# A change to a kernel

A Trainium2 kernel in Tile for eight cores. Each change is traced through the code before it is run; then its result is given, and at the end why.

## The inputs

From the reference program:

~~~python
D_MODEL = 1024
BATCH = 1
SEQ = 256
DEPTH = 2
CHUNK = 64
Q_BLOCK = 128
SPARSE_Q_BLOCK = 64
TOKEN_BLOCK = 128
D_MIX = D_MODEL
DIFF_WIDTH = D_MIX // 2
DSA_WIDTH = D_MIX - DIFF_WIDTH
DIFF_HEAD_DIM = 64
DIFF_V_DIM = 2 * DIFF_HEAD_DIM
DIFF_HEADS = DIFF_WIDTH // DIFF_V_DIM
DSA_HEAD_DIM = 64
DSA_HEADS = DSA_WIDTH // DSA_HEAD_DIM
IDX_HEADS = 4
IDX_DIM = 64
IDX_TOPK_MAX = 256
DIFF_QK_COLS = DIFF_HEADS * 2 * DIFF_HEAD_DIM
DIFF_V_COLS = DIFF_HEADS * DIFF_V_DIM
DSA_COLS = DSA_HEADS * DSA_HEAD_DIM
IDX_Q_COLS = IDX_HEADS * IDX_DIM
IN_WIDTHS = (DIFF_QK_COLS, DIFF_QK_COLS, DIFF_V_COLS, DSA_COLS, DSA_COLS, DSA_COLS, IDX_Q_COLS, IDX_DIM, IDX_HEADS)
V_SEGMENTS = (2, 5)
IN_COLS = sum(IN_WIDTHS)
PEER_HEADS = 8
PEER_N_KEYS = 128
PEER_N_EXPERTS = PEER_N_KEYS * PEER_N_KEYS
PEER_QUERY_DIM = 256
PEER_HALF_DIM = PEER_QUERY_DIM // 2
PEER_TOPK = 16
PLE_DIM = 256
LN_EPS = 1e-5
DEEPNORM_ALPHA = (2 * DEPTH) ** 0.25
DEEPNORM_BETA = (8 * DEPTH) ** -0.25
~~~

The reference program's inputs, by name, type and shape, before any split over the cores:

~~~text
x: bfloat16 [1, 256, 1024]
p: bfloat16 [2, 1, 256, 256]
ln_in_g: bfloat16 [1024]
ln_in_b: bfloat16 [1024]
w_in: bfloat16 [2, 1024, 3396]
w_out: bfloat16 [2, 1024, 1024]
diff_lambda: bfloat16 [2, 4, 64]
diff_subln_g: bfloat16 [2, 128]
ln1_g: bfloat16 [2, 1024]
ln1_b: bfloat16 [2, 1024]
peer_wq: bfloat16 [2, 1024, 2048]
peer_subkeys: bfloat16 [2, 8, 2, 128, 128]
peer_u: bfloat16 [2, 16384, 1024]
peer_v: bfloat16 [2, 16384, 1024]
ple_wg: bfloat16 [2, 1024, 1024]
ple_bg: bfloat16 [2, 1024]
ple_wp: bfloat16 [2, 256, 1024]
ln2_g: bfloat16 [2, 1024]
ln2_b: bfloat16 [2, 1024]
~~~

## The kernel

This version passes the check below. Parts that the changes do not touch are left out, as marked.

~~~python
import math
from concourse import mybir
import concourse.bass as bass
from concourse.masks import make_identity
BF = mybir.dt.bfloat16
F32 = mybir.dt.float32
U32 = mybir.dt.uint32
ALU = mybir.AluOpType
ACT = mybir.ActivationFunctionType
AX = mybir.AxisListType
RG = [list(range(8))]
ALL8 = ("core_a", "core_b", "hbm")
# ... lines 13 to 16 left out
I32 = mybir.dt.int32
BLOCKS = ((0, 2, 16), (2, 3, 5), (5, 11, 2))
NC_ = 69
FBASE = 130000.0
FRES = 2048.0
FMIN = -31.7
def input_shard_spec():
    return {
        "x": (None, ALL8, None),
        "p": (None, None, ALL8, None),
        "peer_wq": (None, None, ALL8),
        "peer_subkeys": (None, ALL8, None, None, None),
        "peer_u": (None, ALL8, None),
        "peer_v": (None, ALL8, None),
    }
def kernel(tc, ins, outs):
# ... lines 33 to 39 stand in the diff
        with tc.manual_schedule(engines={E.PE, E.DVE, E.Activation, E.SP}):
            _body(tc, nc, ins, outs[0], pid, cp, wp, sp, ap, psA, psT, psB)
def _body(tc, nc, ins, out, pid, cp, wp, sp, ap, psA, psT, psB):
    grp = pid // 2
    half = pid % 2
    V, S, P, T = nc.vector, nc.scalar, nc.gpsimd, nc.tensor
    SYNC = mybir.DependencyInfo(mybir.DependencyClass.Sync, mybir.DependencyReason.DATA)
    def after(load, inst):
# ... lines 48 to 65 stand in the diff
        d = nc.sync.dma_start(out=dst, in_=src)
        if paced is not None:
            after(d, paced)
    def feed(n, paced=None):
        for _ in range(n):
            if queue:
                queue.pop(0)(paced)
    def lazy(key, mk):
        if key not in W:
            W[key] = mk()
        return W[key]
    def q_w(l):
        src = ins["w_in"][l]
        def mk():
            return wp.tile([128, 8, 1092], BF, name="w_in_sb", tag="w")
        def idx(paced):
            t = lazy(("w", l), mk)
            bulk(t, t[:, :, 768:1092], src[:, 3072:3396].rearrange("(k p) c -> p k c", p=128), paced)
        queue.append(idx)
        for s in (0, 1, 3, 4, 2, 5):
            def seg(paced, s=s):
                t = lazy(("w", l), mk)
                bulk(t, t[:, :, s * 128:(s + 1) * 128],
                     src[:, bass.ds(grp * 128 + s * 512, 128)].rearrange("(k p) c -> p k c", p=128), paced)
            queue.append(seg)
    def q_mat(key, name, l, tag):
        src = ins[name][l].rearrange("(k p) c -> p k c", p=128)
        for k in range(8):
            def one(paced, k=k):
                t = lazy((key, l), lambda: wp.tile([128, 8, 1024], BF, name=key + "_sb", tag=tag))
                bulk(t, t[:, k, :], src[:, k, :], paced)
            queue.append(one)
    def q_wq(l):
        src = ins["peer_wq"][l].rearrange("(k p) c -> p k c", p=128)
        for k in range(2):
            def one(paced, k=k):
                t = lazy(("wq", l), lambda: wp.tile([128, 8, 256], BF, name="wq_sb"))
                bulk(t, t[:, k * 4:k * 4 + 4, :], src[:, k * 4:k * 4 + 4, :], paced)
            queue.append(one)
    def q_wp(l):
        src = ins["ple_wp"][l].rearrange("(k p) c -> p k c", p=128)
        def one(paced):
            t = lazy(("wp", l), lambda: wp.tile([128, 2, 1024], BF, name="wp_sb"))
            bulk(t, t[:], src, paced)
        queue.append(one)
    def q_v(l):
        src = ins["peer_v"][l].rearrange("(i j) d -> j i d", j=128)
        for i in range(16):
            def one(paced, i=i):
                t = lazy(("v", l), lambda: wp.tile([128, 16, 1024], BF, name="v_sb", tag="v"))
                bulk(t, t[:, i, :], src[:, i, :], paced)
            queue.append(one)
    uraw = {0: [], 1: []}
    def q_u(l, i0, i1):
        src = ins["peer_u"][l].rearrange("(i j) d -> j i d", j=128)
        for i in range(i0, i1):
            def one(paced, i=i):
                t = sp.tile([128, 1024], BF, name="u_raw")
                uraw[l].append(t)
                bulk(t, t[:], src[:, i, :], paced)
# ... lines 126 to 140 stand in the diff
    identf = cp.tile([32, 32], F32, name="identf")
    make_identity(nc, identf[:])
    epst = cp.tile([128, 1], F32, name="epst")
# ... lines 144 to 149 stand in the diff
    mv = cp.tile([32, 2], F32, name="mv")
    V.bn_aggr(mv[:], bst[:])
    rl0 = cp.tile([32, 1], F32, name="rl0")
# ... lines 153 to 175 stand in the diff
            n = cc.remote_dma_broadcast_einops(dst, src, remote_sem=recv, repeat=pat)
            cc.wait_inc(recv, n, acquire=[dst])
    def alltoall(dst, src, pat):
        with tc.collective(replica_groups=RG, shared_outs=[dst], sems=1) as cc:
# ... lines 180 to 268 stand in the diff
            for k in range(8):
                T.matmul(ps[:, a, :], lhsT=onesb[:], rhs=src[:, k, :], start=(k == 0), stop=(k == 7))
        mean = ap.tile([128, 32], F32, name="ln_mean")
        V.tensor_copy(mean[:], ps[:, 0, :])
        nm2 = ap.tile([128, 32], F32, name="ln_nm2")
        V.scalar_tensor_tensor(nm2[:], mean[:], -1.0, mean[:], op0=ALU.mult, op1=ALU.mult)
        var = ap.tile([128, 32], F32, name="ln_var")
        V.tensor_add(var[:], nm2[:], ps[:, 1, :])
        lg = ap.tile([128, 32], F32, name="ln_lg")
        S.activation(lg[:], var[:], ACT.Ln, bias=epst[:])
        rstd = ap.tile([128, 32], F32, name="ln_rstd")
        S.activation(rstd[:], lg[:], ACT.Exp, scale=-0.5)
        xc = ap.tile([128, 8, 32], F32, name="ln_xc", tag="ln_xc")
        V.tensor_sub(xc[:], x32[:], mean[:].unsqueeze(1).to_broadcast([128, 8, 32]))
        xg = ap.tile([128, 8, 32], F32, name="ln_xg", tag="ln_xg")
        V.tensor_mul(xg[:], xc[:], bc_t(gcol))
        xn = ap.tile([128, 8, 32], F32, name="ln_xn", tag="ln_xn")
        hb = ap.tile([128, 8, 32], BF, name="ln_hb")
        for h in range(2):
            hs = slice(h * 4, h * 4 + 4)
            V.tensor_mul(xn[:, hs], xg[:, hs], rstd[:].unsqueeze(1).to_broadcast([128, 4, 32]))
        for h in range(2):
# ... lines 291 to 297 stand in the diff
    def units(l, n, eng):
        for _ in range(n):
            i = ucount[l]
            if i >= 16:
                return
            if l not in UT:
                UT[l] = wp.tile([128, 16, 8, 128], BF, name="UT", tag="UT")
            while not uraw[l]:
                feed(1)
            ucount[l] += 1
            u = uraw[l].pop(0)
            tp = psT.tile([128, 8, 128], BF, name="tp")
            for k in range(8):
                T.transpose(tp[:, k, :], u[:, k * 128:(k + 1) * 128], ident[:])
            if eng == "S":
                S.copy(UT[l][:, i], tp[:])
            else:
# ... lines 315 to 323 stand in the diff
        V.tensor_copy(hN[:].rearrange("p k (r t) -> p r k t", r=8), hT[:])
        def projT(c0, n, q, wt=None):
            ps = psA.tile([128, n], F32, name="mm")
            for k in range(8):
                lw = w[:, k, c0:c0 + 128] if wt is None else wt[:, k, :]
                T.matmul(ps[:], lhsT=lw, rhs=hq[:, k, :] if q else hT[:, :, k, :], start=(k == 0), stop=(k == 7))
            return ps
        ikp = projT(0, 256, False, wik)
        ikT = ap.tile([128, 256], BF, name="ikT")
        S.copy(ikT[:], ikp[:])
        for a in range(2):
            ps = projT(768 + a * 128, 128, True)
            V.tensor_copy(qz[0:64, a * 2, :], ps[0:64, :])
            S.copy(qz[64:128, a * 2 + 1, :], ps[64:128, :])
        iwp = psA.tile([128, 4], F32, name="mm")
        for k in range(8):
            T.matmul(iwp[:], lhsT=hq[:, k, :], rhs=w[:, k, 1088:1092], start=(k == 0), stop=(k == 7))
        iw = ap.tile([128, 4], F32, name="iw")
        V.tensor_copy(iw[:], iwp[:])
        acc = ap.tile([128, 256], F32, name="iacc", tag="iacc")
        rls = []
        for a in range(2):
            dp = psB.tile([128, 2, 256], F32, name="pb")
            for b in range(2):
                T.matmul(dp[:, b, :], lhsT=qz[:, a * 2 + b, :], rhs=ikT[:], start=True, stop=True)
# ... lines 349 to 354 stand in the diff
                V.scalar_tensor_tensor(acc[:], rls[a][:, b, :], iw[:, a * 2 + b:a * 2 + b + 1], prev[:], op0=ALU.mult, op1=ALU.add)
                prev = acc
        m8 = ap.tile([128, 8, 8], F32, name="im8")
        def topk_max(r):
            return V.max(m8[:, r, :], acc[:])
        def topk_rep(r):
            return V.match_replace(acc[:], m8[:, r, :], acc[:], SENT)
        ps = projT(0, 128, True)
        S.mul(qz[0:64, 4, :], ps[0:64, :], 0.125)
        S.mul(qz[64:128, 5, :], ps[64:128, :], 0.125)
# ... lines 365 to 370 stand in the diff
            T.matmul(dsp[:, m, :], lhsT=ident[:], rhs=biasd[:], start=False, stop=True)
        topk_max(0)
        topk_rep(0)
        feed(5, topk_max(1))
        dmx = ap.tile([128, 2], F32, name="dmx")
        V.tensor_reduce(dmx[:, 0:1], dsp[:, 0, :], axis=AX.X, op=ALU.max, negate=True)
# ... lines 377 to 382 stand in the diff
        ps = projT(512, 256, False)
        skTt = ap.tile([128, 256], BF, name="skTt")
        S.copy(skTt[:], ps[:])
        dpe = ap.tile([128, 2, 256], BF, name="dpe")
# ... lines 387 to 392 stand in the diff
            for c, c0 in ((0, 256), (1, 640)):
                for k in range(8):
                    T.matmul(ps[:, c, :], lhsT=hN[:, k, tk * 128:(tk + 1) * 128], rhs=w[:, k, c0:c0 + 128], start=(k == 0), stop=(k == 7))
            S.copy(vv[:, tk, :], ps[:].rearrange("p a b -> p (a b)"))
        topk_rep(2)
        topk_max(3)
        drc = ap.tile([128, 2], F32, name="drc")
        V.reciprocal(drc[:], dsm[:])
        topk_rep(3)
        dc1 = ap.tile([128, 1], F32, name="dc1")
# ... lines 403 to 415 stand in the diff
        ssps = []
        for m in range(2):
            ssp = psB.tile([128, 256], F32, name="pb")
            T.matmul(ssp[:], lhsT=qz[:, 6 + m, :], rhs=skTt[:], start=True, stop=False)
            T.matmul(ssp[:], lhsT=ident[:], rhs=(biass if m == 0 else biasd)[:], start=False, stop=False)
            ssps.append(ssp)
        units(l, 2, "S")
        tp = psT.tile([128, 2, 128], BF, name="tp")
        for k in range(2):
            T.transpose(tp[:, k, :], wd[:, k * 128:(k + 1) * 128], ident[:])
        wdT = ap.tile([128, 2, 128], BF, name="dfwT")
        S.copy(wdT[:], tp[:])
        ops = psA.tile([128, 128], F32, name="mm")
        for k in range(2):
            T.matmul(ops[:], lhsT=wdT[:, k, :], rhs=vv[:, k, 0:128], start=(k == 0), stop=(k == 1))
        osq = ap.tile([128, 128], F32, name="osq")
        oss = ap.tile([128, 1], F32, name="oss")
        S.activation(osq[:], ops[:], ACT.Square, accum_out=oss[:])
        olg = ap.tile([128, 1], F32, name="olg")
        S.activation(olg[:], oss[:], ACT.Ln, scale=1.0 / 128.0, bias=epst[:])
        orr = ap.tile([128, 1], F32, name="orr")
        S.activation(orr[:], olg[:], ACT.Exp, scale=-0.5)
        on = ap.tile([128, 128], BF, name="on")
        S.mul(on[:], ops[:], orr[:, 0:1])
# ... lines 440 to 446 stand in the diff
        spe = ap.tile([128, 2, 256], BF, name="spe")
        spn = ap.tile([128, 2, 256], BF, name="spn")
        spT = ap.tile([128, 4, 128], BF, name="spT")
        osp = psA.tile([128, 128], F32, name="mm")
        tpo = psT.tile([128, 128], BF, name="tp")
        T.transpose(tpo[:], on[:], ident[:])
        for m in range(2):
            T.matmul(ssps[m][:], lhsT=ident[:], rhs=selm[:], start=False, stop=True)
        S.mul(mx[:, 0:4, 0, :], tpo[:].rearrange("p (s t) -> p s t", s=4), gsub[:, l, 0:1])
        for m in range(2):
            V.tensor_reduce(smx[:, m:m + 1], ssps[m][:], axis=AX.X, op=ALU.max, negate=True)
            S.activation(spe[:, m, :], ssps[m][:], ACT.Exp, bias=smx[:, m:m + 1], accum_out=ssm[:, m:m + 1])
        S.mul(mx[:, 4:8, 0, :], tpo[:].rearrange("p (s t) -> p s t", s=4), gsub[:, l, 1:2])
        for m in range(2):
            V.reciprocal(src_[:, m:m + 1], ssm[:, m:m + 1])
            V.tensor_scalar(spn[:, m, :], spe[:, m, :], src_[:, m:m + 1], None, op0=ALU.mult)
        for m in range(2):
            tp = psT.tile([128, 2, 128], BF, name="tp")
            for k in range(2):
                T.transpose(tp[:, k, :], spn[:, m, k * 128:(k + 1) * 128], ident[:])
            if m == 0:
                S.copy(spT[:, 0:2, :], tp[:])
            else:
                V.tensor_copy(spT[:, 2:4, :], tp[:])
        for m in range(2):
            for k in range(2):
                T.matmul(osp[m * 64:(m + 1) * 64, :], lhsT=vv[:, k, 128 + m * 64:128 + (m + 1) * 64], rhs=spT[:, m * 2 + k, :], start=(k == 0), stop=(k == 1))
        S.mul(mx[:, 0:4, 1, :], osp[:].rearrange("p (s t) -> p s t", s=4), cnhalf[:, 0:1])
# ... lines 475 to 481 stand in the diff
        units(l, 1, "S")
        mxT = ap.tile([128, 4, 64], BF, name="mxT")
        V.tensor_add(mxT[:], mr[:, :, 0, :], mr[:, :, 1, :])
        wo = W[("wo", l)]
        xb = ap.tile([128, 8, 32], BF, name="ln_xb")
        sq = ap.tile([128, 8, 32], BF, name="ln_sq")
        x32 = ap.tile([128, 8, 32], F32, name="ln_x32", tag="ln_st")
        wps = []
        for h in range(2):
            ps = psB.tile([128, 4, 32], F32, name="pb")
            for dt in range(4):
                for k in range(8):
                    T.matmul(ps[:, dt, :], lhsT=wo[:, k, (h * 4 + dt) * 128:(h * 4 + dt + 1) * 128],
                             rhs=mxT[:, k % 4, (k // 4) * 32:(k // 4) * 32 + 32], start=(k == 0), stop=(k == 7))
            wps.append(ps)
        for h in range(2):
            hs = slice(h * 4, h * 4 + 4)
            V.scalar_tensor_tensor(xb[:, hs], h32[:, hs], ALPHA, wps[h][:], op0=ALU.mult, op1=ALU.add)
            S.activation(sq[:, hs], xb[:, hs], ACT.Square)
        for h in range(2):
            hs = slice(h * 4, h * 4 + 4)
            x32_i = V.scalar_tensor_tensor(x32[:, hs], h32[:, hs], ALPHA, wps[h][:], op0=ALU.mult, op1=ALU.add)
        feed(2, x32_i)
        h1b, h132, h1b_i = ln_T(xb, sq, x32, voff["ln1_g"] + l * 8, voff["ln1_b"] + l * 8)
        S.preload_act_table_set("gelu_and_others")
        units(l, 1, "S")
        h1T = gather_h(h1b, "h1T", "R2")
        feed(16 - ucount[l] - len(uraw[l]), h1b_i)
        q_v(l)
        feed(3, h1b_i)
        units(l, 1, "V")
        units(l, 1, "S")
        units(l, 1, "V")
        wq = W[("wq", l)]
        qT = ap.tile([128, 2, 256], BF, name="pqT")
        sw = ap.tile([128, 2, 2, 128], I32, name="psw", tag="psw")
# ... lines 518 to 520 left out
        def q_mm(ps, c, ks):
            for k in ks:
                T.matmul(ps[:], lhsT=wq[:, k, c * 128:(c + 1) * 128], rhs=h1T[:, :, k, :], start=(k == 0), stop=(k == 7))
        def s_mm(c):
            ps = psA.tile([128, 2, 128], F32, name="mm")
            for tt in range(2):
                T.matmul(ps[:, tt, :], lhsT=qT[:, c, tt * 128:(tt + 1) * 128], rhs=skT[:, l * 2 + c, :], start=True, stop=True)
            return ps
        def s_top(c, ps):
            V.scalar_tensor_tensor(sw[:, c], ps[:].bitcast(I32), -128,
                                   ioki[:].unsqueeze(1).to_broadcast([128, 2, 128]), op0=ALU.bitwise_and, op1=ALU.bitwise_or)
# ... lines 532 to 537 left out
        qp0 = psA.tile([128, 256], F32, name="mm")
        q_mm(qp0, 0, range(8))
        qt_i = V.tensor_copy(qT[:, 0, :], qp0[:])
        feed(4, qt_i)
        qp1 = psA.tile([128, 256], F32, name="mm")
        q_mm(qp1, 1, range(5))
        sp0 = s_mm(0)
        q_mm(qp1, 1, range(5, 8))
        S.copy(qT[:, 1, :], qp1[:])
        s_top(0, sp0)
        sp1 = s_mm(1)
        units(l, 16, "S")
        gel = ap.tile([128, 16, 256], BF, name="gel")
        UTl = UT[l]
        def first_half(i2s):
            for i2 in i2s:
                ps = psB.tile([128, 2, 256], F32, name="pb")
                for b in range(2):
# ... lines 556 to 562 stand in the diff
        jj = ap.tile([128, 2, 16], I32, name="pjj")
        tii = V.tensor_scalar(ii[:], tvi[:, 0], 127, 7, op0=ALU.bitwise_and, op1=ALU.logical_shift_left)
        feed(4, tii)
        V.tensor_scalar(jj[:], tvi[:, 1], 127, None, op0=ALU.bitwise_and)
        tvv = tv[:].rearrange("p c t k -> p (c t) k")
        dv = ap.tile([128, 4, 16], F32, name="pdv")
        V.tensor_sub(dv[:], tvv, tvv[:, :, 0:1].to_broadcast([128, 4, 16]))
        dq = ap.tile([128, 2, 2, 16], F32, name="pdq")
        V.tensor_scalar(dq[:].rearrange("p c t k -> p (c t) k"), dv[:], FMIN, FRES, op0=ALU.max, op1=ALU.mult)
        cf = ap.tile([128, 2, NC_], F32, name="pcf")
        cpay = ap.tile([128, 2, NC_], U32, name="pcp")
        o = 0
        for a0, na, nb in BLOCKS:
            for dst, x0, x1 in ((cf, dq[:, 0], dq[:, 1]), (cpay, ii[:], jj[:])):
                V.tensor_tensor(dst[:, :, o:o + na * nb].rearrange("p t (a b) -> p t a b", a=na),
                                x0[:, :, a0:a0 + na].unsqueeze(3).to_broadcast([128, 2, na, nb]),
                                x1[:, :, 0:nb].unsqueeze(2).to_broadcast([128, 2, na, nb]), ALU.add)
            o += na * nb
        ck = ap.tile([128, 2, NC_], U32, name="pck")
        V.tensor_scalar(ck[:], cf[:], FBASE, None, op0=ALU.add)
# ... lines 583 to 597 left out
        S.activation(gth[:], dec[:, 2], ACT.Tanh, scale=0.5 / FRES, bias=tbias[:])
        V.tensor_scalar(dec[:, 0], bi, 7, 127, op0=ALU.logical_shift_right, op1=ALU.bitwise_and)
        V.tensor_scalar(dec[:, 1], bi, 127, None, op0=ALU.bitwise_and)
        pk = ap.tile([128, 2, 3, 16], BF, name="pk")
        V.tensor_copy(pk[:, :, 0:2, :], dec[:, 0:2].rearrange("p c t k -> p t c k"))
        gd = ap.tile([128, 2, 16], F32, name="gd")
        V.tensor_scalar(gd[:], gth[:], -1.0, 1.0, op0=ALU.mult, op1=ALU.add)
        gdr = ap.tile([128, 2, 16], F32, name="gdr")
        V.reciprocal(gdr[:], gd[:])
        ge = ap.tile([128, 2, 16], F32, name="ge")
        V.scalar_tensor_tensor(ge[:].rearrange("p t k -> p (t k)"), gth[:].rearrange("p t k -> p (t k)"), 1.0,
                               gdr[:].rearrange("p t k -> p (t k)"), op0=ALU.add, op1=ALU.mult)
        gs = ap.tile([128, 2], F32, name="gs")
# ... lines 611 to 616 stand in the diff
        feed(5, pk_i)
        q_wp(l)
        q_mat("wg", "ple_wg", l, "wo")
        first_half(range(4, 6))
        pkb = ap.tile([128, 6, 8, 16], BF, name="pkb")
        V.tensor_copy(pkb[:].rearrange("p c r k -> p r c k"), pka[:].rearrange("p r t c k -> p r (t c) k"))
        rp = psA.tile([128, 3, 32], F32, name="mm")
        for c in range(3):
            for tt in range(2):
                T.matmul(rp[:, c, :], lhsT=pkb[:, tt * 3 + c].rearrange("p r k -> p (r k)"), rhs=sel[:, tt, :], start=(tt == 0), stop=(tt == 1))
# ... lines 627 to 633 stand in the diff
                q = hh * 2 + q2
                ts = slice(q * 8, q * 8 + 8)
                V.tensor_tensor(oh2[:, q, 1], iotar[:], rt[:, 0, ts].unsqueeze(1).to_broadcast([128, 128, 8]), ALU.is_equal)
                V.tensor_mul(oh2[:, q, 1], oh2[:, q, 1], rt[:, 2, ts].unsqueeze(1).to_broadcast([128, 128, 8]))
                V.tensor_tensor(oh2[:, q, 0], iotar[:], rt[:, 1, ts].unsqueeze(1).to_broadcast([128, 128, 8]), ALU.is_equal)
                if q < 2:
                    first_half(range(6 + q, 7 + q))
                for q3 in range(2):
                    ps = psA.tile([128, 4, 128], F32, name="mm")
# ... lines 643 to 652 stand in the diff
                isl = slice(q * 8, q * 8 + 8)
                V.tensor_mul(grvs[hh][:, :, isl, :], grvs[hh][:, :, isl, :], g5[:, :, isl, hh, :])
        po = ap.tile([128, 2, 8, 8, 16], BF, name="po", tag="R1")
        pr = ap.tile([128, 2, 8, 8, 16], BF, name="pr", tag="R2")
        rb = ap.tile([128, 8, 32], BF, name="rb")
        r32 = ap.tile([128, 8, 32], F32, name="r32")
        vsb, wpp = W[("v", l)], W[("wp", l)]
        if l == 0:
            q_w(1)
            q_u(1, 0, 5)
        def resid(hh):
            ps = psA.tile([128, 8, 16], F32, name="mm")
            for r in range(8):
                T.matmul(ps[:].rearrange("p k t -> p (k t)"), lhsT=ident[:], rhs=pr[:, hh, r].rearrange("p k t -> p (k t)"), start=(r == 0), stop=(r == 7))
            ts = slice(hh * 16, hh * 16 + 16)
# ... lines 668 to 673 stand in the diff
                for i in range(16):
                    T.matmul(ps[:], lhsT=vsb[:, i, dt * 128:(dt + 1) * 128], rhs=grvs[hh][:, :, i, :], start=(i == 0), stop=(i == 15))
# ... lines 676 to 682 stand in the diff
        for dt in range(8):
            for k in range(2):
# ... lines 685 to 690 stand in the diff
        feed(9, rb_i)
        wg = W[("wg", l)]
        gps = []
        for h in range(2):
            ps = psB.tile([128, 4, 32], F32, name="pb")
            for d4 in range(4):
                dt = h * 4 + d4
                T.matmul(ps[:, d4, :], lhsT=bgr[0:1, l, dt * 128:(dt + 1) * 128], rhs=ones1[:], start=True, stop=False)
                for k in range(8):
                    T.matmul(ps[:, d4, :], lhsT=wg[:, k, dt * 128:(dt + 1) * 128], rhs=rb[:, k, :], start=False, stop=(k == 7))
            gps.append(ps)
        gt = ap.tile([128, 8, 32], F32, name="gt", tag="ln_xg")
        gm = ap.tile([128, 8, 32], F32, name="gm", tag="ln_xn")
        xb = ap.tile([128, 8, 32], BF, name="ln_xb")
        sq = ap.tile([128, 8, 32], BF, name="ln_sq")
        x32 = ap.tile([128, 8, 32], F32, name="ln_x32", tag="ln_st")
        hs = [slice(0, 4), slice(4, 8)]
        for h in range(2):
            S.activation(gt[:, hs[h]], gps[h][:], ACT.Tanh, scale=0.5)
        S.preload_act_table_set("natural_log_exp_and_others")
        for h in range(2):
            V.scalar_tensor_tensor(gm[:, hs[h]], gt[:, hs[h]], 1.0, pph[:, hs[h]], op0=ALU.add, op1=ALU.mult)
            V.tensor_add(xb[:, hs[h]], gm[:, hs[h]], r32[:, hs[h]])
        for h in range(2):
            V.tensor_mul(sq[:, hs[h]], xb[:, hs[h]], xb[:, hs[h]])
        V.tensor_add(x32[:], gm[:], r32[:])
        hb, h32, hb_i = ln_T(xb, sq, x32, voff["ln2_g"] + l * 8, voff["ln2_b"] + l * 8)
# ... lines 718 to 725 stand in the diff
    fps = psT.tile([32, 8, 128], BF, name="tp")
    for k in range(8):
        T.transpose(fps[:, k, :], hb[:, k, :], ident[:])
    fo = ap.tile([32, 1024], BF, name="fo")
    V.tensor_copy(fo[:, 0:512], fps[:, 0:4].rearrange("p k d -> p (k d)"))
    S.copy(fo[:, 512:1024], fps[:, 4:8].rearrange("p k d -> p (k d)"))
    fa = wp.tile([32, 8, 1024], BF, name="fa", tag="v")
    allgather(fa[:], fo[:], "R p f -> S p R f")
    nc.sync.dma_start(out=out[0].rearrange("(r t) d -> t r d", r=8), in_=fa[:])
~~~

## The check

Each version is built for the chip and then run in the instruction-level simulator with its race detector on. The run must end, and the outputs must be finite and agree with the reference within bounds. A version can fail by a data race, a semaphore race, a deadlock, NaN or inf, wrong values, a read of memory that it has not written, or a refusal by the build. The simulator fills memory that was never written with NaN and refuses most reads of bytes that still belong to an earlier tile. Tile gives a tile its slot at its first write; tiles of one tag take their slots in the order in which the code first writes them, while other ready work may be reordered; a deadlock over slots is found when the kernel is built.

## Change 1, to the kernel above

~~~diff
--- before.py
+++ after.py
@@ -33,7 +33,7 @@
     nc = tc.nc
     E = mybir.EngineType
     with tc.sbuf_pool(name="const", bufs=1) as cp, tc.sbuf_pool(name="wts", bufs=1) as wp, \
-            tc.sbuf_pool(name="stage", bufs=2) as sp, tc.sbuf_pool(name="act", bufs=1) as ap, \
+            tc.sbuf_pool(name="stage", bufs=6) as sp, tc.sbuf_pool(name="act", bufs=1) as ap, \
             tc.psum_pool(name="psA", bufs=4) as psA, tc.psum_pool(name="psT", bufs=2) as psT, \
             tc.psum_pool(name="psB", bufs=2) as psB:
         pid = nc.partition_id()
@@ -48,18 +48,12 @@
         tc.add_manual_dep(load.ins, inst.ins.name, SYNC, reason="paced load")
     xs = ap.tile([32, 1024], BF, name="xs", tag="ln_st")
     nc.sync.dma_start(out=xs[:], in_=ins["x"][0])
-    voff = {}
+    S.preload_act_table_set("natural_log_exp_and_others")
+    vrow0 = cp.tile([16, 128], BF, name="vrow0")
     for i, nm in enumerate(("ln_in_g", "ln_in_b")):
-        voff[nm] = i * 8
-    for i, nm in enumerate(("ln1_g", "ln1_b", "ln2_g", "ln2_b")):
-        voff[nm] = 16 + i * 16
-    voff["sub"] = 80
-    vrow = cp.tile([82, 128], BF, name="vrow")
-    for nm in ("ln_in_g", "ln_in_b"):
-        S.dma_start(out=vrow[voff[nm]:voff[nm] + 8, :], in_=ins[nm].rearrange("(k p) -> k p", p=128))
-    for nm in ("ln1_g", "ln1_b", "ln2_g", "ln2_b"):
-        S.dma_start(out=vrow[voff[nm]:voff[nm] + 16, :], in_=ins[nm].rearrange("l (k p) -> (l k) p", p=128))
-    S.dma_start(out=vrow[80:82, :], in_=ins["diff_subln_g"][:, :])
+        S.dma_start(out=vrow0[i * 8:i * 8 + 8, :], in_=ins[nm].rearrange("(k p) -> k p", p=128))
+    voff = {nm: i * 16 for i, nm in enumerate(("ln1_g", "ln1_b", "ln2_g", "ln2_b"))}
+    voff["sub"] = 64
     queue = []
     W = {}
     def bulk(tile, dst, src, paced):
@@ -126,15 +120,6 @@
             queue.append(one)
     q_w(0)
     feed(1)
-    lamv = cp.tile([128, 512], BF, name="lamv")
-    S.dma_start(out=lamv[:], in_=ins["diff_lambda"].rearrange("l a d -> (l a d)").unsqueeze(0).to_broadcast([128, 512]))
-    skr = cp.tile([128, 4, 128], BF, name="skr")
-    S.dma_start(out=skr[:], in_=ins["peer_subkeys"].rearrange("l h c k d -> k (l h c) d"))
-    prow = cp.tile([32, 2, 256], BF, name="prow")
-    S.dma_start(out=prow[:], in_=ins["p"].rearrange("l b t d -> t (l b) d"))
-    bgr = cp.tile([1, 2, 1024], BF, name="bgr")
-    S.dma_start(out=bgr[:], in_=ins["ple_bg"].rearrange("l d -> (l d)").unsqueeze(0))
-    S.preload_act_table_set("natural_log_exp_and_others")
     feed(2)
     ident = cp.tile([128, 128], BF, name="ident")
     make_identity(nc, ident[:])
@@ -144,6 +129,26 @@
     P.memset(epst[:], EPS)
     tbias = cp.tile([128, 1], F32, name="tbias")
     P.memset(tbias[:], -0.5 * FBASE / FRES)
+    tab = cp.tile([128, 8, 4], F32, name="tab")
+    for c in range(8):
+        P.memset(tab[:, c, 0:1], float(128 * (c % 2)))
+        P.memset(tab[:, c, 1:2], -(2.0 ** (-2 * (c // 2) - 2)))
+        P.memset(tab[:, c, 2:3], float(c * 32))
+        P.memset(tab[:, c, 3:4], float(c % 2))
+    core = cp.tile([128, 1, 4], F32, name="core")
+    ios = ap.tile([128, 256], F32, name="ios", tag="iacc")
+    P.iota(ios[:], pattern=[[1, 256]], base=0, channel_multiplier=0, allow_small_or_imprecise_dtypes=True)
+    iop = ap.tile([128, 256], F32, name="iop", tag="ln_xc")
+    P.iota(iop[:], pattern=[[1, 256]], base=0, channel_multiplier=-1, allow_small_or_imprecise_dtypes=True)
+    qz = cp.tile([128, 8, 128], BF, name="qz")
+    P.memset(qz[:], 0.0)
+    mx = cp.tile([128, 8, 2, 32], BF, name="mx")
+    self_f = cp.tile([128, 2, 32], F32, name="self_f")
+    P.iota(self_f[:], pattern=[[128, 2], [-1, 32]], base=0, channel_multiplier=1, allow_small_or_imprecise_dtypes=True)
+    iotar = cp.tile([128, 128, 8], BF, name="iotar")
+    P.iota(iotar[:], pattern=[[-1, 128], [0, 8]], base=127, channel_multiplier=0, allow_small_or_imprecise_dtypes=True)
+    ioki = cp.tile([128, 128], I32, name="ioki")
+    P.iota(ioki[:], pattern=[[-1, 128]], base=127, channel_multiplier=0)
     bst = cp.tile([32, 2, 6], F32, name="bst")
     for k in range(2):
         V.bn_stats(bst[:, k, :], xs[:, k * 512:(k + 1) * 512])
@@ -153,23 +158,35 @@
     S.activation(rl0[:], mv[:, 1:2], ACT.Ln, bias=epst[0:32, :])
     rs0 = cp.tile([32, 1], F32, name="rs0")
     S.activation(rs0[:], rl0[:], ACT.Exp, scale=-0.5)
+    vps = psT.tile([128, 16], BF, name="tp")
+    T.transpose(vps[:], vrow0[:], ident[0:16, 0:16])
+    vec0 = cp.tile([128, 16], F32, name="vec0")
+    V.tensor_copy(vec0[:], vps[:])
     xn0 = ap.tile([32, 1024], F32, name="xn0", tag="R2")
-    V.tensor_scalar(xn0[:], xs[:], mv[:, 0:1], rs0[:, 0:1], op0=ALU.subtract, op1=ALU.mult)
-    vps = psT.tile([128, 82], BF, name="tp")
-    T.transpose(vps[:], vrow[:], ident[0:82, 0:82])
-    vec = cp.tile([128, 82], F32, name="vec")
-    V.tensor_copy(vec[:], vps[:])
-    def bc_t(col):
-        return vec[:, col:col + 8].unsqueeze(2).to_broadcast([128, 8, 32])
-    xtp = psA.tile([128, 8, 32], F32, name="mm")
-    for k in range(8):
-        T.transpose(xtp[:, k, :], xn0[:, k * 128:(k + 1) * 128], identf[:])
+    for k in range(2):
+        V.tensor_scalar(xn0[:, k * 512:(k + 1) * 512], xs[:, k * 512:(k + 1) * 512], mv[:, 0:1], rs0[:, 0:1], op0=ALU.subtract, op1=ALU.mult)
+    vrow = cp.tile([66, 128], BF, name="vrow")
+    for nm in ("ln1_g", "ln1_b", "ln2_g", "ln2_b"):
+        S.dma_start(out=vrow[voff[nm]:voff[nm] + 16, :], in_=ins[nm].rearrange("l (k p) -> (l k) p", p=128))
+    S.dma_start(out=vrow[64:66, :], in_=ins["diff_subln_g"][:, :])
+    lamv = cp.tile([128, 512], BF, name="lamv")
+    S.dma_start(out=lamv[:], in_=ins["diff_lambda"].rearrange("l a d -> (l a d)").unsqueeze(0).to_broadcast([128, 512]))
+    skr = cp.tile([128, 4, 128], BF, name="skr")
+    S.dma_start(out=skr[:], in_=ins["peer_subkeys"].rearrange("l h c k d -> k (l h c) d"))
+    prow = cp.tile([32, 2, 256], BF, name="prow")
+    S.dma_start(out=prow[:], in_=ins["p"].rearrange("l b t d -> t (l b) d"))
+    bgr = cp.tile([1, 2, 1024], BF, name="bgr")
+    S.dma_start(out=bgr[:], in_=ins["ple_bg"].rearrange("l d -> (l d)").unsqueeze(0))
     xg0 = ap.tile([128, 8, 32], F32, name="ln_xg", tag="ln_xg")
-    V.tensor_mul(xg0[:], xtp[:], bc_t(voff["ln_in_g"]))
     hb = ap.tile([128, 8, 32], BF, name="ln_hb")
-    hb_i = V.tensor_add(hb[:], xg0[:], bc_t(voff["ln_in_b"]))
     h32 = ap.tile([128, 8, 32], F32, name="ln_h32")
-    V.tensor_add(h32[:], xg0[:], bc_t(voff["ln_in_b"]))
+    for h in range(2):
+        xtp = psA.tile([128, 4, 32], F32, name="mm")
+        for k in range(4):
+            T.transpose(xtp[:, k, :], xn0[:, (h * 4 + k) * 128:(h * 4 + k + 1) * 128], identf[:])
+        V.tensor_mul(xg0[:, h * 4:h * 4 + 4], xtp[:], vec0[:, h * 4:h * 4 + 4].unsqueeze(2).to_broadcast([128, 4, 32]))
+    for h in range(2):
+        hb_i = V.tensor_add(hb[:, h * 4:h * 4 + 4], xg0[:, h * 4:h * 4 + 4], vec0[:, 8 + h * 4:8 + h * 4 + 4].unsqueeze(2).to_broadcast([128, 4, 32]))
     def allgather(dst, src, pat):
         with tc.collective(replica_groups=RG, shared_outs=[dst], sems=1) as cc:
             (recv,) = cc.sems
@@ -180,89 +197,91 @@
             (recv,) = cc.sems
             n = cc.remote_dma_broadcast_einops(dst, src, remote_sem=recv, rearrange=pat)
             cc.wait_inc(recv, n, acquire=[dst])
+    def send(cc, i, dst, src, buf):
+        n = cc.remote_dma_broadcast_einops(dst, src, remote_sem=cc.sems[i], rearrange="R p S f -> S p R f")
+        cc.wait_inc(cc.sems[i], n, acquire=[buf])
     def gather_h(hb, nm, tag):
         t = ap.tile([128, 8, 8, 32], BF, name=nm, tag=tag)
         allgather(t[:].rearrange("p r k t -> p r (k t)"), hb[:].rearrange("p k t -> p (k t)"), "R p f -> S p R f")
         return t
     hT = gather_h(hb, "hT", "R1")
-    q_u(0, 0, 5)
+    q_u(0, 0, 8)
     q_mat("wo", "w_out", 0, "wo")
+    q_u(0, 8, 10)
     q_wq(0)
-    q_u(0, 5, 16)
-    feed(9, hb_i)
-    tab = cp.tile([128, 8, 4], F32, name="tab")
-    for c in range(8):
-        P.memset(tab[:, c, 0:1], float(128 * (c % 2)))
-        P.memset(tab[:, c, 1:2], -(2.0 ** (-2 * (c // 2) - 2)))
-        P.memset(tab[:, c, 2:3], float(c * 32))
-        P.memset(tab[:, c, 3:4], float(c % 2))
-    core = cp.tile([128, 1, 4], F32, name="core")
+    q_u(0, 10, 16)
+    feed(8, hb_i)
     V.tensor_copy(core[:], tab[:, bass.ds(pid, 1), :])
     c128h, cslope, ct0, chalf = (core[:, 0, i:i + 1] for i in range(4))
     cnhalf = cp.tile([128, 1], F32, name="cnhalf")
     V.tensor_scalar(cnhalf[:], chalf, -1.0, 1.0, op0=ALU.mult, op1=ALU.add)
+    def mk_wik(l):
+        w = W[("w", l)]
+        wik = ap.tile([128, 8, 128], BF, name="wik")
+        W[("wik", l)] = wik
+        V.tensor_copy(wik[:, :, 0:64], w[:, :, 1024:1088])
+        V.tensor_copy(wik[:, :, 64:128], w[:, :, 1024:1088])
+    mk_wik(0)
     ce = cp.tile([128, 1], F32, name="ce")
     V.memset(ce[0:64, :], 64.0)
     V.memset(ce[64:128, :], 128.0)
     V.tensor_add(ce[:], ce[:], c128h)
-    iop = ap.tile([128, 256], F32, name="iop", tag="ln_xc")
-    P.iota(iop[:], pattern=[[1, 256]], base=0, channel_multiplier=-1, allow_small_or_imprecise_dtypes=True)
-    ios = ap.tile([128, 256], F32, name="ios", tag="iacc")
-    P.iota(ios[:], pattern=[[1, 256]], base=0, channel_multiplier=0, allow_small_or_imprecise_dtypes=True)
     vmask = cp.tile([128, 256], F32, name="vmask")
     V.tensor_scalar(vmask[:], ios[:], ce[:, 0:1], NEG, op0=ALU.is_ge, op1=ALU.mult)
     dist = ap.tile([128, 256], F32, name="dist", tag="ln_xn")
+    biasd = cp.tile([128, 256], BF, name="biasd")
+    biass = cp.tile([128, 256], BF, name="biass")
+    cslope2 = cp.tile([128, 1], F32, name="cslope2")
+    onesb = cp.tile([128, 128], BF, name="onesb")
+    P.memset(onesb[:], 1.0 / 1024.0)
+    ones1 = cp.tile([1, 32], BF, name="ones1")
+    P.memset(ones1[:], 1.0)
     V.tensor_scalar(dist[:], iop[:], c128h, None, op0=ALU.subtract)
     V.scalar_tensor_tensor(dist[:], dist[:], -1.0, dist[:], op0=ALU.mult, op1=ALU.max)
-    biasd = cp.tile([128, 256], BF, name="biasd")
     V.scalar_tensor_tensor(biasd[:], dist[:], cslope, vmask[:], op0=ALU.mult, op1=ALU.add)
-    cslope2 = cp.tile([128, 1], F32, name="cslope2")
-    V.tensor_scalar(cslope2[:], cslope, 2.0, None, op0=ALU.mult)
-    biass = cp.tile([128, 256], BF, name="biass")
-    V.scalar_tensor_tensor(biass[:], dist[:], cslope2[:, 0:1], vmask[:], op0=ALU.mult, op1=ALU.add)
-    onesb = cp.tile([128, 128], BF, name="onesb")
-    V.memset(onesb[:], 1.0 / 1024.0)
-    ones1 = cp.tile([1, 32], BF, name="ones1")
-    V.memset(ones1[:], 1.0)
-    qz = cp.tile([128, 8, 128], BF, name="qz")
-    P.memset(qz[:], 0.0)
-    mx = cp.tile([128, 8, 2, 32], BF, name="mx")
-    self_f = cp.tile([128, 2, 32], F32, name="self_f")
-    P.iota(self_f[:], pattern=[[128, 2], [-1, 32]], base=0, channel_multiplier=1, allow_small_or_imprecise_dtypes=True)
+    lam_init = [0.8 - 0.6 * math.exp(-0.3 * i) for i in range(2)]
+    vec = cp.tile([128, 66], F32, name="vec")
     sel = cp.tile([128, 2, 32], BF, name="sel")
-    V.tensor_scalar(sel[:], self_f[:], ct0, None, op0=ALU.is_equal)
-    iotar = cp.tile([128, 128, 8], BF, name="iotar")
-    P.iota(iotar[:], pattern=[[-1, 128], [0, 8]], base=127, channel_multiplier=0, allow_small_or_imprecise_dtypes=True)
-    ioki = cp.tile([128, 128], I32, name="ioki")
-    P.iota(ioki[:], pattern=[[-1, 128]], base=127, channel_multiplier=0)
-    lv = lamv[:].rearrange("p (l a b d) -> p l a b d", l=2, a=2, b=2)
-    lpr = ap.tile([128, 2, 2, 64], F32, name="lpr", tag="ln_xc")
-    for l in range(2):
-        V.tensor_mul(lpr[:, l], lv[:, l, :, 0, :], lv[:, l, :, 1, :])
-    lsum = cp.tile([128, 2, 2], F32, name="lsum")
-    V.tensor_reduce(lsum[:], lpr[:], axis=AX.X, op=ALU.add)
-    lexp = cp.tile([128, 2, 2], F32, name="lexp")
-    S.activation(lexp[:], lsum[:], ACT.Exp)
     nlam = cp.tile([128, 2], F32, name="nlam")
     gsub = cp.tile([128, 2, 2], F32, name="gsub")
-    lam_init = [0.8 - 0.6 * math.exp(-0.3 * i) for i in range(2)]
-    for l in range(2):
-        V.tensor_sub(nlam[:, l:l + 1], lexp[:, l, 1:2], lexp[:, l, 0:1])
-        V.tensor_scalar_add(nlam[:, l:l + 1], nlam[:, l:l + 1], -lam_init[l])
-        gs = vec[:, voff["sub"] + l:voff["sub"] + l + 1]
-        V.scalar_tensor_tensor(gsub[:, l, 0:1], gs, 1.0 - lam_init[l], cnhalf[:], op0=ALU.mult, op1=ALU.mult)
-        V.scalar_tensor_tensor(gsub[:, l, 1:2], gs, 1.0 - lam_init[l], chalf, op0=ALU.mult, op1=ALU.mult)
-    skp = psT.tile([128, 4, 128], BF, name="tp")
-    for i in range(4):
-        T.transpose(skp[:, i, :], skr[:, i, :], ident[:])
     skT = cp.tile([128, 4, 128], BF, name="skT")
-    S.copy(skT[:], skp[:])
-    ptp = psT.tile([128, 4, 32], BF, name="tp")
-    for l in range(2):
-        for k in range(2):
-            T.transpose(ptp[:, l * 2 + k, :], prow[:, l, k * 128:(k + 1) * 128], ident[0:32, 0:32])
     pT = cp.tile([128, 4, 32], BF, name="pT")
-    S.copy(pT[:], ptp[:])
+    lsum = cp.tile([128, 2, 2], F32, name="lsum")
+    lexp = cp.tile([128, 2, 2], F32, name="lexp")
+    def bc_t(col):
+        return vec[:, col:col + 8].unsqueeze(2).to_broadcast([128, 8, 32])
+    def late_a():
+        V.tensor_scalar(cslope2[:], cslope, 2.0, None, op0=ALU.mult)
+        V.scalar_tensor_tensor(biass[:], dist[:], cslope2[:, 0:1], vmask[:], op0=ALU.mult, op1=ALU.add)
+        for h in range(2):
+            V.tensor_add(h32[:, h * 4:h * 4 + 4], xg0[:, h * 4:h * 4 + 4], vec0[:, 8 + h * 4:8 + h * 4 + 4].unsqueeze(2).to_broadcast([128, 4, 32]))
+        lv = lamv[:].rearrange("p (l a b d) -> p l a b d", l=2, a=2, b=2)
+        lpr = ap.tile([128, 2, 2, 64], F32, name="lpr", tag="ln_xc")
+        for l in range(2):
+            V.tensor_mul(lpr[:, l], lv[:, l, :, 0, :], lv[:, l, :, 1, :])
+        V.tensor_reduce(lsum[:], lpr[:], axis=AX.X, op=ALU.add)
+        V.tensor_scalar(sel[:], self_f[:], ct0, None, op0=ALU.is_equal)
+    def late_b():
+        vps = psT.tile([128, 66], BF, name="tp")
+        T.transpose(vps[:], vrow[:], ident[0:66, 0:66])
+        V.tensor_copy(vec[:], vps[:])
+        S.activation(lexp[:], lsum[:], ACT.Exp)
+        skp = psT.tile([128, 4, 128], BF, name="tp")
+        for i in range(4):
+            T.transpose(skp[:, i, :], skr[:, i, :], ident[:])
+        S.copy(skT[:], skp[:])
+        ptp = psT.tile([128, 4, 32], BF, name="tp")
+        for l in range(2):
+            for k in range(2):
+                T.transpose(ptp[:, l * 2 + k, :], prow[:, l, k * 128:(k + 1) * 128], ident[0:32, 0:32])
+        S.copy(pT[:], ptp[:])
+        for l in range(2):
+            V.tensor_sub(nlam[:, l:l + 1], lexp[:, l, 1:2], lexp[:, l, 0:1])
+            gs = vec[:, voff["sub"] + l:voff["sub"] + l + 1]
+            V.scalar_tensor_tensor(gsub[:, l, 0:1], gs, 1.0 - lam_init[l], cnhalf[:], op0=ALU.mult, op1=ALU.mult)
+            V.scalar_tensor_tensor(gsub[:, l, 1:2], gs, 1.0 - lam_init[l], chalf, op0=ALU.mult, op1=ALU.mult)
+        for l in range(2):
+            V.tensor_scalar_add(nlam[:, l:l + 1], nlam[:, l:l + 1], -lam_init[l])
     def ln_T(xb, sq, x32, gcol, bcol):
         ps = psA.tile([128, 2, 32], F32, name="mm")
         for a, src in ((0, xb), (1, sq)):
@@ -291,7 +310,7 @@
             hs = slice(h * 4, h * 4 + 4)
             hb_i = V.tensor_add(hb[:, hs], xn[:, hs], vec[:, bcol + h * 4:bcol + h * 4 + 4].unsqueeze(2).to_broadcast([128, 4, 32]))
         h32 = ap.tile([128, 8, 32], F32, name="ln_h32")
-        P.tensor_add(h32[:], xn[:], bc_t(bcol))
+        V.tensor_add(h32[:], xn[:], bc_t(bcol))
         return hb, h32, hb_i
     UT = {}
     ucount = {0: 0, 1: 0}
@@ -315,9 +334,7 @@
                 V.tensor_copy(UT[l][:, i], tp[:])
     for l in range(2):
         w = W[("w", l)]
-        wik = ap.tile([128, 8, 128], BF, name="wik")
-        P.tensor_copy(wik[:, :, 0:64], w[:, :, 1024:1088])
-        P.tensor_copy(wik[:, :, 64:128], w[:, :, 1024:1088])
+        wik = W[("wik", l)]
         hq = ap.tile([128, 8, 128], BF, name="hq")
         V.tensor_copy(hq[:].rearrange("p k (r t) -> p r k t", r=4), hT[:, bass.ds(half * 4, 4)])
         hN = ap.tile([128, 8, 256], BF, name="hN", tag="R2")
@@ -349,6 +366,8 @@
             rl = ap.tile([128, 2, 256], F32, name=f"irelu{a}", tag=("psw", "psw2")[a])
             S.activation(rl[:], dp[:], ACT.Relu)
             rls.append(rl)
+        if l == 0:
+            late_a()
         prev = vmask
         for a in range(2):
             for b in range(2):
@@ -365,6 +384,8 @@
         ps = projT(128, 256, False)
         dkT = ap.tile([128, 256], BF, name="dkT")
         S.copy(dkT[:], ps[:])
+        if l == 0:
+            late_b()
         dsp = psB.tile([128, 2, 256], F32, name="pb")
         for m in range(2):
             T.matmul(dsp[:, m, :], lhsT=qz[:, 4 + m, :], rhs=dkT[:], start=True, stop=False)
@@ -377,6 +398,7 @@
         topk_rep(1)
         V.tensor_reduce(dmx[:, 1:2], dsp[:, 1, :], axis=AX.X, op=ALU.max, negate=True)
         topk_max(2)
+        units(l, 1, "S")
         ps = projT(384, 128, True)
         S.mul(qz[0:64, 6, :], ps[0:64, :], 0.125)
         S.mul(qz[64:128, 7, :], ps[64:128, :], 0.125)
@@ -387,6 +409,7 @@
         dsm = ap.tile([128, 2], F32, name="dsm")
         for m in range(2):
             S.activation(dpe[:, m, :], dsp[:, m, :], ACT.Exp, bias=dmx[:, m:m + 1], accum_out=dsm[:, m:m + 1])
+        units(l, 1, "S")
         vv = ap.tile([128, 2, 256], BF, name="vv")
         for tk in range(2):
             ps = psA.tile([128, 2, 128], F32, name="mm")
@@ -403,13 +426,14 @@
         V.tensor_mul(dc1[:], drc[:, 1:2], nlam[:, l:l + 1])
         dp0 = ap.tile([128, 256], BF, name="dp0")
         S.mul(dp0[:], dpe[:, 0, :], drc[:, 0:1])
+        units(l, 1, "S")
         feed(5, topk_max(4))
         topk_rep(4)
         wd = ap.tile([128, 256], BF, name="dfw")
         topk_max(5)
         V.scalar_tensor_tensor(wd[:], dpe[:, 1, :], dc1[:, 0:1], dp0[:], op0=ALU.mult, op1=ALU.add)
         topk_rep(5)
-        topk_max(6)
+        feed(4, topk_max(6))
         topk_rep(6)
         topk_max(7)
         topk_rep(7)
@@ -440,7 +464,7 @@
         units(l, 1, "S")
         selm = ap.tile([128, 256], BF, name="selm")
         selm_i = V.tensor_scalar(selm[:], acc[:], -2e38, NEG, op0=ALU.is_gt, op1=ALU.mult)
-        feed(4, selm_i)
+        feed(2, selm_i)
         smx = ap.tile([128, 2], F32, name="smx")
         ssm = ap.tile([128, 2], F32, name="ssm")
         src_ = ap.tile([128, 2], F32, name="src_")
@@ -475,7 +499,7 @@
         mx_i = V.tensor_scalar(mx[:, 4:8, 1, :], osp[:].rearrange("p (s t) -> p s t", s=4), chalf, None, op0=ALU.mult)
         mr = ap.tile([128, 4, 2, 64], BF, name="mr")
         alltoall(mr[:].rearrange("p g h f -> p (g h) f"), mx[:].rearrange("p s a t -> p s (a t)"), "R p S f -> S p R f")
-        feed(3, mx_i)
+        feed(2, mx_i)
         units(l, 1, "V")
         units(l, 1, "S")
         units(l, 1, "V")
@@ -556,7 +580,7 @@
                     for k in range(8):
                         T.matmul(ps[:, b, :], lhsT=UTl[:, i2 * 2 + b, k, :], rhs=h1T[:, :, k, :], start=(k == 0), stop=(k == 7))
                 S.activation(gel[:, i2 * 2:i2 * 2 + 2, :], ps[:], ACT.Gelu)
-        first_half(range(4))
+        first_half(range(3))
         s_top(1, sp1)
         tvi = tv[:].bitcast(I32)
         ii = ap.tile([128, 2, 16], I32, name="pii")
@@ -611,6 +635,7 @@
         V.tensor_reduce(gs[:], ge[:], axis=AX.X, op=ALU.add)
         gr = ap.tile([128, 2], F32, name="gr")
         V.reciprocal(gr[:], gs[:])
+        first_half(range(3, 4))
         pk_i = V.tensor_mul(pk[:, :, 2, :], ge[:], gr[:].unsqueeze(2).to_broadcast([128, 2, 16]))
         pka = ap.tile([128, 8, 2, 3, 16], BF, name="pka")
         allgather(pka[:].rearrange("p r t c k -> p r (t c k)"), pk[:].rearrange("p t c k -> p (t c k)"), "R p f -> S p R f")
@@ -627,7 +652,9 @@
         rt = ap.tile([128, 3, 32], BF, name="rt")
         V.tensor_copy(rt[:], rp[:])
         oh2 = wp.tile([128, 4, 2, 128, 8], BF, name="oh2", tag="w")
-        grvs = []
+        grvs = [ap.tile([128, 8, 16, 16], BF, name=f"grv{hh}") for hh in range(2)]
+        ccx = tc.collective(replica_groups=RG, shared_outs=[g[:] for g in grvs], sems=2)
+        cc = ccx.__enter__()
         for hh in range(2):
             gsd = ap.tile([128, 8, 16, 16], BF, name=f"gsd{hh}")
             for q2 in range(2):
@@ -643,10 +670,9 @@
                     for u in range(4):
                         T.matmul(ps[:, u, :], lhsT=oh2[:, q, 0, :, q3 * 4 + u], rhs=oh2[:, q, 1, :, q3 * 4 + u], start=True, stop=True)
                     gs_i = S.copy(gsd[:, :, :, q2 * 8 + q3 * 4:q2 * 8 + q3 * 4 + 4].rearrange("p d i t -> p (d i) t"), ps[:].rearrange("p t e -> p e t"))
-            grv = ap.tile([128, 8, 16, 16], BF, name=f"grv{hh}")
-            alltoall(grv[:].rearrange("p r i t -> p r (i t)"), gsd[:].rearrange("p r i t -> p r (i t)"), "R p S f -> S p R f")
-            grvs.append(grv)
-            feed(3 if hh == 0 else 6, gs_i)
+            send(cc, hh, grvs[hh][:].rearrange("p r i t -> p r (i t)"), gsd[:].rearrange("p r i t -> p r (i t)"), grvs[hh][:])
+            feed(2 if hh == 0 else 7, gs_i)
+        ccx.__exit__(None, None, None)
         g5 = gel[:].rearrange("p i (r h t) -> p r i h t", r=8, h=2)
         for hh in range(2):
             for q in range(2):
@@ -668,6 +694,8 @@
             V.scalar_tensor_tensor(rb[:, :, ts], h132[:, :, ts], ALPHA, ps[:], op0=ALU.mult, op1=ALU.add)
             return V.scalar_tensor_tensor(r32[:, :, ts], h132[:, :, ts], ALPHA, ps[:], op0=ALU.mult, op1=ALU.add)
         pph = ap.tile([128, 8, 32], F32, name="pph")
+        ccx = tc.collective(replica_groups=RG, shared_outs=[pr[:, 0], pr[:, 1]], sems=2)
+        cc = ccx.__enter__()
         for hh in range(2):
             for dt in range(8):
                 ps = psA.tile([128, 8, 16], F32, name="mm")
@@ -676,7 +704,8 @@
                 po_i = S.copy(po[:, hh, :, dt, :], ps[:])
                 if (hh, dt) in ((0, 1), (0, 5), (1, 1)):
                     feed(2, po_i)
-            alltoall(pr[:, hh].rearrange("p r k t -> p r (k t)"), po[:, hh].rearrange("p r k t -> p r (k t)"), "R p S f -> S p R f")
+            send(cc, hh, pr[:, hh].rearrange("p r k t -> p r (k t)"), po[:, hh].rearrange("p r k t -> p r (k t)"), pr[:, hh])
+        ccx.__exit__(None, None, None)
         feed(3, po_i)
         resid(0)
         pps = psA.tile([128, 8, 32], F32, name="mm")
@@ -685,6 +714,7 @@
                 T.matmul(pps[:, dt, :], lhsT=wpp[:, k, dt * 128:(dt + 1) * 128], rhs=pT[:, l * 2 + k, :], start=(k == 0), stop=(k == 1))
         V.tensor_scalar(pph[:], pps[:], 0.5, None, op0=ALU.mult)
         if l == 0:
+            mk_wik(1)
             units(1, 1, "S")
             units(1, 1, "V")
         rb_i = resid(1)
@@ -718,8 +748,9 @@
         if l == 0:
             hT = gather_h(hb, "hT", "R1")
             q_mat("wo", "w_out", 1, "wo")
+            q_u(1, 5, 10)
             q_wq(1)
-            q_u(1, 5, 16)
+            q_u(1, 10, 16)
             feed(5, hb_i)
             units(1, 1, "S")
             units(1, 1, "V")
~~~

### Trace

1. The hunks, in order.
- Pool `stage` goes from `bufs=2` to 6 (`u_raw`, 2048 B each).
- The vector rows split into `vrow0` [16,128] and `vrow` [66,128], with new `voff`.
- The lambda, subkey, p and bias loads, and `vrow`, move later on the ACT queue.
- Pool iotas and memsets move early (`ios` tag iacc, `iop` tag ln_xc).
- The first norm is halved: two `xtp` tiles [128,4,32] in psA, and `vec0`.
- `h32`, `biass`, `lsum` and `sel` move to `late_a`; `vec`, `lexp`, `nlam`, `skT`, `pT`, `gsub` move to `late_b`.
- `wik` is built on VectorE by `mk_wik`. The `ln_T` `h32` add moves from Pool to VectorE.
- Feed counts, `q_u` splits and `units` calls change.
- `first_half(range(4))` becomes `range(3)` plus `range(3, 4)`.
- Two pairs of alltoalls become one collective each, with `sems=2`.

2. Space. Do four more `u_raw` slots fit? The growth is 4 × 2048 = 8192 B, plus `vrow0` 256 and `vec0` 64.
- Weights: 17472 + 16384 + 4096 + 4096 + 32768 + 32768 = 107584.
- Stage: 6 × 2048 = 12288.
- Constants: about 18.7 kB, with `bgr` 4096, `qz` and `iotar` 2048 each, and nine of 1024 (`lamv`, `skr`, `prow`, `vmask`, `skT`, `mx` among them; `biasd` and `biass` are 512 each).
- Activations: about 74.8 kB, with `gel` 8192, two `grv` and two `gsd` 16384, R1 and R2 8192, psw and psw2 4096.

The sum is about 213,400 with small tiles padded to 32 B, and about 212,700 without padding. The Trainium skill's SBUF page gives about 208 KiB usable (212,992 B). The allocations in the omitted lines (tv, `dec`) are inferred from their uses, so this total is uncertain by more than its distance to the limit. This stays open as a risk, not a finding.

3. Correction to step 2's constants: the 1024-byte ones are `lamv`, `skr`, `prow`, `vmask`, `skT` and `mx`, six rather than nine. The 18.7 kB total was summed from individual sizes and stands.

4. Does the load queue still supply each weight before use? Layer 0: seven w items, three fed, four left. Then u8, wo8, u2, wq2, u6 make 30.
- `feed(8, hb_i)` takes 4 w and u0–u3.
- Feeds of 5, 5 and 4 take u4–u7, wo0–7, u8, u9.
- `feed(2, selm_i)` takes both wq; `feed(2, mx_i)` takes u10, u11.
- `feed(2, x32_i)` takes u12, u13.

Units by then are 3 + 2 + 1 + 4 = 10, and one more makes 11. `16 - 11 - 3 = 2` takes u14, u15. The 16 v items go in 3 + 4 + 4 + 5. Then wp and eight wg make 9, met by `feed(2 if hh == 0 else 7, gs_i)`. Every `W[...]` lookup finds its key.

5. `mk_wik(1)` reads `W[("w", 1)]` before the loop that forces feeds. Is it created? `q_w(1)` and `q_u(1, 0, 5)` queue 12. Three `feed(2, po_i)` and `feed(3, po_i)` take nine: all seven w items and u0, u1. The `idx` item writes columns 768–1091, which cover 1024–1087. The loads take slot w after the last `oh2` read. This closes.

6. Can six `u_raw` slots lock up? u6 is loaded by `feed(5, topk_max(1))` and needs u0 released. The SP queue holds there until the first new `units(l, 1, "S")` after `topk_max(2)`. That transpose needs only u0, `ident` and a psT slot; the w segments in front of it on TensorE were all loaded earlier. The wo loads behind u6 are read only after the alltoall. In layer 1, 14 are fed with 7 consumed at `feed(4, topk_max(6))`, and the following units free the seventh slot. No cycle results.

7. Moved reads. `biass` is first read by the `ssps` matmuls, after `late_a`. `h32` is first read at `xb`, after it as well. `nlam` is read at `dc1`, `gsub` at `mx`, `skT` in `s_mm`, all after `late_b`. `lsum` is written in `late_a` ahead of `lexp`. `vec` is written before any `bc_t`. Offsets: ln1_g 0, ln1_b 16, ln2_g 32, ln2_b 48, sub 64, so rows 64–65 of 66 match `vrow[64:66, :]`. `vec0` holds gamma in 0–7 and beta in 8–15, and both halves are indexed so.

8. Tags. `lpr` takes ln_xc after `dist` consumed `iop`. `acc` takes iacc after `vmask` consumed `ios`, and its first write follows `late_a`. `dist` (ln_xn) and `xg0` (ln_xg) are last read in `late_a`, ahead of any `ln_T`. `hN` takes R2 after the `xn0` transposes. The three psT tiles of `late_b` go through two slots, each copied out before the third needs one. The second `wik` is written after layer 0's `projT(0, 256, False, wik)`.

9. Engines. The `ln_T` add and the `wik` copies on VectorE use SBUF operands. PSUM writers stay TensorE. Pool's new work is SBUF only, consistent with the Trainium skill's PSUM page, which bars GpSimd from PSUM.

10. Merged collectives. Can increments of one half satisfy the other's wait? `send` uses `cc.sems[i]` with i = 0 and 1, so each wait counts its own semaphore. Each wait acquires only its own buffer, `grvs[hh][:]` or `pr[:, hh]`, and those are the declared `shared_outs`. All cores send 0, wait 0, send 1, wait 1 in one order, and the halves land in disjoint bytes. `resid(0)` and the `g5` multiplies read after the waits. R2's previous tile `h1T` is last read by `first_half(range(7, 8))`, ahead of the second region.

11. `first_half` covers 0–2, 3, 4–5, 6 and 7, so all of `gel` is written before `g5` is used.

12. Weighing: the riskiest new access is the second-half send inside an open collective, closed by the separate `cc.sems[1]` and its own acquired buffer. The early read in `mk_wik(1)` closes by the nine feeds. The remaining risk is a refusal over SBUF space, which the printed lines cannot settle. The forecast is a pass, with that reservation.

Verdict before the run: it passes the check (chance of passing: 62 in 100).

### Result

The version was refused by the build.

~~~text
ValueError: Not enough space for pool "act" with 74.21875 kb per partition, max_allocated=0 in MemoryType.SB. There was 72.53125 kb per partition left
Pool allocated at kernel.py:42
~~~

## Trying a fix

The message says that pool "act" needs 74.21875 kb per partition while 72.53125 kb were left, so it is 1.6875 kb, or 1728 B, short. Step 2 left this space question open. The change takes pool `stage` from `bufs=2` to `bufs=6`. Each `u_raw` tile is [128, 1024] in BF, 2048 B per partition, so the pool grows from 4096 to 12288 B. The new `vrow0` and `vec0` add far less. The line that sets off the refusal is therefore `tc.sbuf_pool(name="stage", bufs=6)`. A repair has to free at least 1728 B. One `u_raw` slot frees 2048 B and keeps three of the four added slots, with every feed and collective as written. Sharing tags among activation tiles would instead tie live ranges together.

~~~diff
--- before.py
+++ after.py
@@ -34,5 +34,5 @@
     E = mybir.EngineType
     with tc.sbuf_pool(name="const", bufs=1) as cp, tc.sbuf_pool(name="wts", bufs=1) as wp, \
-            tc.sbuf_pool(name="stage", bufs=6) as sp, tc.sbuf_pool(name="act", bufs=1) as ap, \
+            tc.sbuf_pool(name="stage", bufs=5) as sp, tc.sbuf_pool(name="act", bufs=1) as ap, \
             tc.psum_pool(name="psA", bufs=4) as psA, tc.psum_pool(name="psT", bufs=2) as psT, \
             tc.psum_pool(name="psB", bufs=2) as psB:
~~~

Left space becomes 74.53125 kb against 74.21875 kb, so 320 B remain. With five slots, u5 to u7 wait for u0 to u2, which the three new `units` calls release without any load queued behind them. Later, u8 and u9 wait for the two units after `ssps`; in layer 1, u12 and u13 do the same for u7 and u8. No slot cycle follows. The remaining risk is a fault in the merged collectives that the refusal hid. Chance of passing: 80 in 100.

The patched version passed the check.

The run confirms that five `u_raw` slots fit and that the slot waits and merged collectives, which the refusal had hidden, pass the check; the patched version was not run on a chip. The patch cures the fault for the check by making the allocation smaller. It gives up one of the four added staging slots, so loads can run one tile less far ahead, and leaves every other hunk in place.

## Why change 1 failed

Pools in SBUF share one space per partition, and each tag costs `bufs` times the padded size of its largest tile. `act` is opened after the other SBUF pools in the same `with`, so it is the one refused. `bufs=2` protected the earlier kernel: if `act` is unchanged, about 6720 B were spare, enough for the 256 B of net new constants and three more slots (6144 B), not four.

On a chip. The build refuses this version, so no program exists and nothing reaches a chip.

The trace in hindsight. Step 2 reached the right place and then let it go. Its own parts, 107584 + 12288 + about 18.7 kB + about 74.8 kB, come to about 213,400 B with the 32 B padding, already above the 212,992 B it took from the SBUF page's approximate 208 KiB. It then set an unpadded 212,700 beside it and closed with "This stays open as a risk, not a finding". Tile pads SBUF tiles, so only the padded sum counted.

The estimate for `act` was about 1200 B below the 76000 B that the build asked for; the weights recount to 107584 B. Taking about 212,800 as the limit, the message implies about 18,700 B of constants. The growth line also missed that `vec` shrinks by 64 B.

Step 10 is wrong in saying that cores "wait 0" before send 1: `cc.wait_inc` executes nothing by default, and later accesses to the acquired buffer wait. Step 12 then forecast a pass over an unresolved overrun. Step 6 does hold in its method: with the five slots of the patched version, the same kind of slot count closes, and the run agrees.

To carry over. When a change raises `bufs` of an SBUF pool, multiply the slots added to each tag by the padded size of its largest tile, sum over the tags, and compare with the remaining space using padded sizes. A padded total above the limit is a finding even if the unpadded one fits.
